# A change to a kernel

A Trainium2 kernel in raw Bass. Each change is traced through the code before it is run; then its result is given, and at the end why.

## The inputs

From the reference program:

~~~python
D_MODEL = 2048
BATCH = 1
SEQ = 128
DEPTH = 2
DEC_BATCH = 1
DEC_SEQ = 256
PAST_LEN = 128
GRID_W = 64
HEAD_DIM = 128
N_Q_HEADS = 12
N_KV_HEADS = 4
Q_PER_KV = N_Q_HEADS // N_KV_HEADS
ATTN_WIDTH = N_Q_HEADS * HEAD_DIM
KV_WIDTH = N_KV_HEADS * HEAD_DIM
WINDOW = 128
BLOCK = 128
ROPE_THETA = 10000.0
FOURIER_GROUPS = 4
FOURIER_WIDTH = D_MODEL // 4
FOURIER_GROUP_DIM = FOURIER_WIDTH // FOURIER_GROUPS
POOL_WINDOWS = (2, 4, 8, 16)
POOL_WIDTH = D_MODEL // 2
POOL_GROUP_DIM = POOL_WIDTH // len(POOL_WINDOWS)
SGU_HEADS = 4
SGU_WIDTH = D_MODEL // 2
SGU_GROUP_DIM = SGU_WIDTH // SGU_HEADS
SGU_CHUNK = 128
MIX_WIDTH = ATTN_WIDTH + FOURIER_WIDTH
IN_WIDTH = 2 * ATTN_WIDTH + 2 * KV_WIDTH + 2 * FOURIER_WIDTH
EVEN_SPLITS = (ATTN_WIDTH, ATTN_WIDTH + KV_WIDTH, ATTN_WIDTH + 2 * KV_WIDTH,
               2 * ATTN_WIDTH + 2 * KV_WIDTH, 2 * ATTN_WIDTH + 2 * KV_WIDTH + FOURIER_WIDTH)
N_ATTN_LAYERS = (DEPTH + 1) // 2
N_POOL_LAYERS = DEPTH // 2
EPS = 1e-6
def setup_inputs(seed: int = 0) -> dict:
    key = jax.random.key(seed)
    ks = jax.random.split(key, 18)
    f32 = jnp.float32
    nrm = lambda k, shp: jax.random.normal(k, shp, f32)
    d_inv = D_MODEL ** -0.5
    return {
        "x_prompt": nrm(ks[0], (BATCH, SEQ, D_MODEL)),
        "x_sample": nrm(ks[1], (DEC_BATCH, DEC_SEQ, D_MODEL)),
        "cache_k": nrm(ks[2], (DEC_BATCH, N_ATTN_LAYERS, PAST_LEN, N_KV_HEADS, HEAD_DIM)),
        "cache_v": nrm(ks[3], (DEC_BATCH, N_ATTN_LAYERS, PAST_LEN, N_KV_HEADS, HEAD_DIM)),
        "c": nrm(ks[4], (DEC_BATCH, D_MODEL)),
        "c_ctx": nrm(ks[5], (D_MODEL,)),
        "w_ada": nrm(ks[6], (DEPTH, D_MODEL, 3 * D_MODEL)) * (0.5 * d_inv),
        "b_ada": nrm(ks[7], (DEPTH, 3 * D_MODEL)) * 0.02,
        "norm_pre": 1.0 + 0.02 * nrm(ks[8], (DEPTH, D_MODEL)),
        "norm_post": 1.0 + 0.02 * nrm(ks[9], (DEPTH, D_MODEL)),
        "w_in": nrm(ks[10], (DEPTH, D_MODEL, IN_WIDTH)) * d_inv,
        "w_out": nrm(ks[11], (DEPTH, MIX_WIDTH, D_MODEL)) * (MIX_WIDTH ** -0.5),
        "attn_sink": 0.5 * nrm(ks[12], (N_ATTN_LAYERS, N_Q_HEADS)),
        "pool_w": nrm(ks[13], (N_POOL_LAYERS, len(POOL_WINDOWS), POOL_GROUP_DIM, POOL_GROUP_DIM)) * (POOL_GROUP_DIM ** -0.5),
        "pool_scale": 1.0 + 0.02 * nrm(ks[14], (N_POOL_LAYERS, POOL_WIDTH)),
        "sgu_norm": 1.0 + 0.02 * nrm(ks[15], (N_POOL_LAYERS, SGU_WIDTH)),
        "sgu_w": nrm(ks[16], (N_POOL_LAYERS, SGU_HEADS, SGU_CHUNK, SGU_CHUNK)) * (SGU_CHUNK ** -0.5),
        "sgu_b": 1.0 + 0.02 * nrm(ks[17], (N_POOL_LAYERS, SGU_HEADS, SGU_CHUNK)),
    }
def setup_inputs(seed=0):
    import zlib
    import numpy as np
    out = dict(_drawn_inputs(seed))
    spreads = {}
    factors = {'norm_pre': 2.951,
     'norm_post': 6.972,
     'attn_sink': 64.0,
     'pool_scale': 64.0,
     'sgu_norm': 58.352,
     'sgu_b': 61.271,
     'cache_k': 8.0,
     'cache_v': 8.0}
    for name, (base, spread) in spreads.items():
        noise = np.random.default_rng([zlib.crc32(name.encode()), seed]).standard_normal(out[name].shape)
        drawn = base * np.exp(spread * noise) if base else spread * noise
        out[name] = __import__('jax').numpy.asarray(drawn.astype(out[name].dtype))
    for name, factor in factors.items():
        out[name] = (out[name] * factor).astype(out[name].dtype)
    return out
~~~

## The kernel

This version passes the check below. Parts that the changes do not touch are left out, as marked.

~~~python
from contextlib import ExitStack
import concourse.bass as bass
from concourse import mybir
F32 = mybir.dt.float32
F32R = mybir.dt.float32r
BF16 = mybir.dt.bfloat16
ALU = mybir.AluOpType
ACT = mybir.ActivationFunctionType
AX = mybir.AxisListType
P = 128
D = 2048
TOKS = 3
NT = TOKS * P
KT = D // P
CW = 512
PIECES = 4
PIECE = D // PIECES
HEADS, KV_HEADS, HD = 12, 4, 128
Q_PER_KV = HEADS // KV_HEADS
ATT = HEADS * HD
EPS = 1e-6
SCALE = HD ** -0.5
WINDOWS = (2, 4, 8, 16)
GROUP = 256
HALF_F = P + 1
IN_CHUNKS = [
# ... lines 27 to 31 left out
N_IN = len(IN_CHUNKS[0])
N_OUT = D // CW
PER_LAYER = N_IN + N_OUT
CHUNKS = [(layer, kind, col) for layer in range(2)
          for kind, col in IN_CHUNKS[layer] + [("out", CW * j) for j in range(N_OUT)]]
NTH = [sum(x[:2] == CHUNKS[c][:2] for x in CHUNKS[:c]) for c in range(len(CHUNKS))]
ROPED = {"k": 0, "q": 1}
GATED = {"ga": 0, "gb": ATT, "gc": 0, "gd": 1024}
L1 = PER_LAYER
LAST = (L1 - 1,)
PAIRS = [(L1 + N_IN + 2 * n, L1 + N_IN + 2 * n + 1) for n in range(2)]
PAIR_OF = {c: p for p, pair in enumerate(PAIRS) for c in pair}
FIRST_PAIR, LAST_PAIR = PAIRS[0][0], len(PAIRS) - 1
PAIR_STEPS = 28
STEPS = [PAIR_STEPS if c in PAIR_OF else KT for c in range(len(CHUNKS))]
HALF_KT = KT // 2
UPS = HALF_KT // 2
PAIR_SEQ = [(op, u) for op in ("b11", "b21", "t1", "b22", "t2") for u in range(UPS)]
PAIR_SEQ += [("t3", 0), ("t3", 1), ("t4", 0), ("t3", 2), ("t3", 3), ("t4", 1), ("t4", 2), ("t4", 3)]
PAIR_SUMS = {"b11": (("W", "a1", True), ("X", "A11", True)), "b21": (("Z", "A12", True), ("W", "a2", False)),
             "t1": (("Y0", "H1", True),), "b22": (("V", "H5", True), ("Y1", "E", True)), "t2": (("X", "G", False),),
             "t3": (("V", "a1", False), ("S", "H3", True)), "t4": (("X", "A22", False),)}
PAIR_OUT = [(0, 0, "W", "b21"), (0, 1, "Z", "b21"), (1, 1, "Y1", "b22"), (1, 0, "V", "t3"), (1, 2, "S", "t3"),
            (0, 2, "X", "t4")]
KEPT_SUMS = (("X", "b11"), ("X", "t2"), ("S", "t3"))
KEEP_P1, KEEP_U2, KEEP_P7 = range(3)
JOINS = {1: 1, "rest": 2, 2: 3, 4: 4, 5: 5}
PAIR_END = (1, 0, 2)
END_ORDER = [(1, 0), (1, 1), (1, 2), (1, 3), (0, 0), (0, 1), (0, 2), (2, 0), (2, 1), (2, 2), (2, 3)]
LATE_SLOT = 3
X_PARTS = [(0, 6), (6, 12), (12, KT)]
TILE_KS = 6
TILE_ORDER = (1, 2, 0)
PLACE = {t: n for n, t in enumerate(TILE_ORDER)}
FINAL = TILE_ORDER[-1]
DIAG_KS = 4
SPLIT_KS = 3
TWO_ENGINES = (1, 2)
X_ORDER = [(TILE_ORDER[0], j) for j in (3, 0, 1, 2)] + [(t, j) for t in TILE_ORDER[1:] for j in (3, 0)]
X_ORDER += [(t, j) for j in (1, 2) for t in TILE_ORDER[1:]]
NTH_PIECE = {x: n for n, x in enumerate(X_ORDER)}
EARLY = D - PIECE
SHIFT_COL, SCALE_COL, GATE_COL = 0, 1, 2
BLOCKS = [(0, GATE_COL), (1, SCALE_COL), (1, SHIFT_COL), (1, GATE_COL)]
GATE_BLOCK = (0, 3)
SCALE_BLOCK, SHIFT_BLOCK = 1, 2
BIAS_ROW = {m: m for m in range(4)}
WEIGHT_ROW = {SCALE_BLOCK: 4, GATE_BLOCK[0]: 5, GATE_BLOCK[1]: 6}
GROUPS = 4
HALF_K = D // 2
WRING = 3
RAW = 4
OPEN_RAW = 2 * RAW
FIRST_RAW = 4
EXTRA_AT = 8
def first_slot(n):
    return n % FIRST_RAW if n < EXTRA_AT else (FIRST_RAW + n - EXTRA_AT) % (FIRST_RAW + 1)
def first_turn(n):
    return sum(first_slot(i) == first_slot(n) for i in range(n + 1))
FIRST = 3
GATE_AT = [(FIRST, s) for s in (10, 12, 14)]
GATE_AT += [(FIRST + 1, s) for s in (2, 4, 8, 10, 12, 14)] + [(FIRST + 2, s) for s in (4, 8, 10, 12, 14)]
GATE_AT += [(c, s) for c in range(FIRST + 3, FIRST + 6) for s in range(4, KT, 2)]
SHIFT_AT = [(FIRST + 6, 3 + 17 * n // 10) for n in range(2 * KT)]
DOT_BLOCKS = [(GATE_BLOCK[0], GATE_AT), (SHIFT_BLOCK, SHIFT_AT)]
DOT_TILES = [(m, j) for m, _ in DOT_BLOCKS for j in range(KT)]
NTH_TILE = {x: n for n, x in enumerate(DOT_TILES)}
DOT_SLOTS = 2
BEFORE_DFT = sum(c * KT + s < (FIRST + 4) * KT + KT - 2 for c, s in GATE_AT) // 2 + DOT_SLOTS
SCALE_AT = (7, 23, 39, 53, 67, 77, 89, 103)
LATE_LOADS = KT
VALUES_LAG = 2
KEPT, SPILLED = 0, (1, 2)
ROUNDS = KT // 2
STAGES = [[0], [1]] + [[2 * r, 2 * r + 1] for r in range(1, ROUNDS)]
STAGE_OF = {k: b for b, ks in enumerate(STAGES) for k in ks}
SLOTS = [2 * len(ks) for ks in STAGES]
VISITS = [2 if b < 3 else 1 for b in range(len(STAGES))]
PAIR = [SLOTS[b] // VISITS[b] for b in range(len(STAGES))]
def round_order(r):
    return (2, 0, 1) if r % 2 == 0 else (1, 0, 2)
OPENING = [(2, 0), (0, 0), (2, 1), (0, 1), (1, 0), (1, 1)]
OPENING += [(c, 2 * r + i) for r in range(1, ROUNDS) for c in round_order(r) for i in range(2)]
HALVES = [(c, r) for r in range(ROUNDS) for c in round_order(r)]
HALVES += [(c, h) for c in range(FIRST, len(CHUNKS)) for h in range(STEPS[c] // 2)]
NTH_HALF = {ch: n for n, ch in enumerate(HALVES)}
PAIR_HALF = NTH_HALF[FIRST_PAIR, 0]
def pair_half(p, op, u):
    return NTH_HALF[PAIRS[p][0], 0] + PAIR_SEQ.index((op, u))
def of_pair(half):
    c, h = HALVES[half]
    p = PAIR_OF[c]
    return (p, *PAIR_SEQ[half - NTH_HALF[PAIRS[p][0], 0]])
def w_slot(half):
    if half < PAIR_HALF:
        return half % WRING
    n = (half - PAIR_HALF) % (WRING + 1)
    return (PAIR_HALF + n) % WRING if n < WRING else LATE_SLOT
def w_before(half):
    return half - WRING if half < PAIR_HALF + WRING else half - WRING - 1
UNITS = [[(c, h)] for c, h in HALVES if c < FIRST]
UNITS += [[(c, h), (c, h + 1)] for c, h in HALVES if c >= FIRST and c not in PAIR_OF and h % 2 == 0]
NTH_UNIT = {ch: n for n, unit in enumerate(UNITS) for ch in unit}
STAYS = []
# ... lines 136 to 141 left out
NTH_STAY = {(c, k): n for n, (c, a, b) in enumerate(STAYS) for k in range(a, b + 1)}
def bank_set(c):
    return (c > 0) if c < FIRST else (c + 1) % 2
def head_units():
    return [(g, t, h) for g in range(HEADS // 4) for t in range(TOKS) for h in range(4)]
def timetable():
    at = {}
    def put(c, s, *entry):
        c, s = (c + s // KT, s % KT) if c not in PAIR_OF else (c + s // PAIR_STEPS, s % PAIR_STEPS)
        at.setdefault(("at", c, s), []).append(entry)
    def pre(c, *entry):
        at.setdefault(("pre", c), []).append(entry)
    def first(n, *entry):
        put(*OPENING[n], *entry)
    pre(0, "x_total")
    pre(0, "warm", OPENING[0][0], 14)
# ... lines 158 to 198 left out
    after = [NTH_HALF[L1, h] for h in range(2)]
# ... lines 200 to 240 left out
    put(L1, 1, "h_a", 2)
    put(L1, 1, "late_tile")
    put(L1, 1, "piece", FINAL, 1)
    put(L1, 1, "h_b", 2)
    put(L1, 1, "xn", 1, 1)
    put(L1, 3, "piece", TILE_ORDER[1], 2)
    put(L1, 3, "piece", FINAL, 2)
    put(L1, 4, "xn", 1, 2)
    put(L1, 6, "xn", 1, 3)
    for k in range(SPLIT_KS, KT):
        put(L1, k - 2 if k < 5 else k - 3, "h", 1, k)
    for c, (layer, kind, _) in enumerate(CHUNKS):
        nxt = c + 1
        if c in PAIR_OF:
            continue
        if kind == "out":
            for n in range(2):
                put(c, 3 + n, "gate_y", c, n)
            if c not in LAST:
                for t in range(TOKS):
                    put(nxt, t, "evac", c, t)
            continue
        step = {"k": 3, "q": 3, "vd": 2}.get(kind, 1)
        if c == KEPT:
            for t in range(TOKS):
                put(FIRST - 1, 14 + t // 2, "evac", c, t)
            continue
        if c == SPILLED[0]:
            first(-4, "evac", c, 1)
            first(-3, "turn", c, 0)
            first(-2, "evac", c, 2)
            first(-2, "turn", c, 1)
            put(FIRST, 0, "turn", c, 2)
            continue
        in_attention = False
        for t in range(TOKS):
            put(nxt, 2 * t + 1 if in_attention else step * t, "evac", c, t)
            if kind in ROPED:
                put(nxt, (step * t + 2) // 2 * 2 + 1, "turn", c, t)
            if kind == "vd":
                put(nxt, step * t + 1, "evac2", c, t)
                put(nxt, step * t + 5, "mix", c, t)
    begin = 4
    for n in range(HEADS * TOKS + VALUES_LAG):
        put(FIRST, begin + 2 * n, "attend", n)
        if 0 < n <= HEADS * TOKS:
            put(FIRST, begin + 2 * n, "turn_p", n - 1)
        if n < HEADS * TOKS:
            put(FIRST, begin + 2 * n, "exp", n)
    for g in range(HEADS // 4):
        put(FIRST, begin + 2 * (12 * g + 11) + 4, "denominator", g)
    for k in range(8):
        put(8, k, "o", 0, k)
        put(L1 + 5 + k // 4, 6 + k % 4, "o", 1, k)
        for layer in range(2):
            put(layer * L1 + N_IN, k + 1, "o", layer, 8 + k)
    for g in range(4):
        put(9, 3 + 3 * g, "dft_ctx", g)
        put(9, 4 + 3 * g, "dft_lat", g)
        put(9, 5 + 3 * g, "dft_ch", g)
        c, s = L1 + 1 + g // 2, 4 + 4 * (g % 2)
        for j in range(2):
            put(c, s + j, "pool", g, j)
            put(c, s + 2 + j, "pool_mix", g, j)
    for g in range(GROUPS):
        for i in range(2):
            put(FIRST, SCALE_AT[2 * g + i], "ada", g, i)
        put(FIRST, SCALE_AT[2 * g + 1] + 4, "ada_cols", g)
    for m, dots_at in DOT_BLOCKS:
        assert len(dots_at) == 2 * KT
        for n, (c, s) in enumerate(dots_at):
            put(c, s, "dot", m, n // 2, n % 2)
        put(c, s + 1, "mods", m)
    for i in range(LATE_LOADS):
        for n in range(4):
            put(L1 + 1, 2 * (4 * i + n) + 4 * (i // 8), "late_dot", i, n // 2, n % 2)
    put(L1 + 9, 5, "mods", GATE_BLOCK[1])
    put(10, 5, "mods", SCALE_BLOCK)
    pre(FIRST_PAIR, "round", PAIR_HALF + 2)
    pre(FIRST_PAIR, "split", PAIR_HALF + 2)
    put(L1 + 8, 8, "combine", "H3")
    for i, entry in ((9, "H1"), (10, "G"), (11, "E")):
        put(FIRST_PAIR, i, "combine", entry)
    for i, entry in ((11, "H1"), (13, "E"), (15, "H5"), (22, "G"), (34, "H3")):
        put(FIRST_PAIR, i, "round_combined", entry)
        put(FIRST_PAIR, i + 2, "split_combined", entry)
    for p, (c, _) in enumerate(PAIRS):
        for u in range(UPS):
            put(c, 19 + 2 * u, "sum", p, u)
        for i, n in ((8, 0), (14, 1), (10, 2)) if p else ((3, 0), (4, 1), (5, 2)):
            put(c, i, "pair_gate", p, n)
        put(c, 29, "pair_gate", p, 3)
        for i, n in ((9, KEEP_P1), (40, KEEP_U2), (50, KEEP_P7)):
            put(c, i, "keep", p, n)
        if p < LAST_PAIR:
            joins = (27, 1), (42, "rest"), (44, 2), (57, 4), (61, 5)
            squares = (22, 0), (31, 1), (47, 2), (52, 3), (60, 4), (64, 5)
            takes = (26, 0), (34, 1), (50, 2), (56, 3), (63, 4), (67, 5)
        else:
            joins = (27, 1), (41, "rest"), (42, 2), (51, 4)
            squares = (22, 0), (31, 1), (44, 2), (50, 3), (51, 4)
            takes = (26, 0), (34, 1), (46, 2), (52, 3), (53, 4)
        for what, steps in (("join", joins), ("square", squares), ("take", takes)):
            for i, n in steps:
                put(c, i, what, p, n)
    p, c = LAST_PAIR, PAIRS[-1][0]
    put(c, 14, "table_end")
    for i, t in ((35, 0), (36, 1)):
        put(c, i, "y_sum", t)
    put(c, 46, "y_end", 1)
    put(c, 47, "invert_end", 1)
    for i, j in ((47, 0), (48, 1), (50, 2), (50, 3)):
        put(c, i, "piece_end", 1, j)
    put(c, 52, "y_end", 0)
    put(c, 54, "invert_end", 0)
    put(c, 54, "piece_end", 0, 0)
    put(c, 55, "piece_end", 0, 1)
    put(c, 55, "scale_piece", 0, 3)
    pre(len(CHUNKS), "y_sum", 2)
    pre(len(CHUNKS), "join", p, 5)
    pre(len(CHUNKS), "square", p, 5)
    pre(len(CHUNKS), "piece_end", 0, 2)
    pre(len(CHUNKS), "take", p, 5)
    pre(len(CHUNKS), "y_end", 2)
    pre(len(CHUNKS), "invert_end", 2)
    for j in range(PIECES):
        pre(len(CHUNKS), "piece_end", 2, j)
    for layer, (c, s) in enumerate(((9, 6), (L1 + 9, 6))):
        put(c, s, "gate_turn", layer)
        put(c, s + 4, "gate_store", layer)
    return at
SIDE = {"first_ada", "first_cols", "h", "h_a", "h_b", "ada", "ada_cols", "gate_turn", "turn", "turn_p", "attend", "o", "dft_ctx", "dft_lat",
        "dft_ch", "pool", "pool_mix", "mix"}
def places():
    yield ("pre", 0)
    for c, s in OPENING:
        yield ("at", c, s)
    for c in range(FIRST, len(CHUNKS)):
        yield ("pre", c)
        for s in range(STEPS[c]):
            yield ("at", c, s)
    yield ("pre", len(CHUNKS))
def hybrid_step(nc, x_prompt, x_sample, x_turned, cond_cols, cond_flat, ada_first, first_cols, ada_tiles, ada_groups, ada_halves,
                mod_cols, w_in, w_out, cache_kt,
                cache_v, sink_units, pool_w, pool_scale, sgu_norm, sgu_wt, sgu_bt,
                identity, rope, window_mask, dft, pool_mats,
                y_prompt, y_sample, new_k, new_v):
    table = timetable()
    side = [e for p in places() for e in table.get(p, ()) if e[0] in SIDE]
    assert len(set(side)) == len(side)
    side_at, used = {}, [0, 0]
    last_ada = side.index(("first_ada", len(STAGES) - 1, VISITS[-1] - 1))
    attention = [n for n, e in enumerate(side) if e[0] == "attend"]
    b = 0
    for n, e in enumerate(side):
        if e[0] == "first_ada":
            b = 1
            if e[2]:
                side_at[e] = side_at["first_ada", e[1], 0]
                continue
        elif n < last_ada:
            b = 0
        elif attention[0] <= n <= attention[-1]:
            b = 0 if e[0] == "attend" else 1
        else:
            b = 1 - b
        side_at[e] = (b, used[b])
        used[b] += 1
    def opening_loads():
        yield from (("first_ada", 0, 0), ("first_ada", 0, 1), ("mm", 0), ("mm", 1))
        yield from (("first_ada", 1, 0), ("first_ada", 1, 1), ("mm", 2))
        yield from (("first_ada", 2, 0), ("first_ada", 2, 1), ("mm", 3), ("first_ada", 2, 2), ("first_ada", 2, 3))
        yield from (("mm", 4), ("mm", 5), ("first_ada", 3, 0))
        for b in range(3, len(STAGES)):
            for i in range(1, 4):
                yield ("mm", 3 * (b - 1) + i - 1)
                yield ("first_ada", b, i)
            if b + 1 < len(STAGES):
                yield ("first_ada", b + 1, 0)
# ... lines 420 to 440 left out
    OPEN_LOADS = sum(len(unit) == 1 for unit in UNITS)
# ... lines 442 to 451 left out
    with ExitStack() as ctx:
        place = [(nc.sbuf_base + 63) // 64 * 64]
        def tensor(name, shape, dt=F32, at=None):
            size = 4
            for n in shape:
                size *= n
            if at is None:
                at = place[0]
                place[0] += (size + 31) // 32 * 32
            return nc.alloc_sbuf_tensor_at(name, [P, *shape], dt, offset=at)
# ... lines 462 to 518 left out
        def in_area(name, shape, at):
            return tensor(name, shape, at=area + 4 * at)
# ... lines 521 to 556 left out
        gate_rows = nc.dram_tensor("gate_rows", (2, 2, D), F32).ap()
        cond_rows = nc.dram_tensor("cond_rows", (2, D), F32).ap()
        dot_slots = [dot_raw, dot_raw2]
        bank = [ctx.enter_context(nc.psum_tensor(f"bank{i}", [P, CW], F32)) for i in range(8)]
# ... lines 561 to 579 left out
        def acc(c, t):
            if c in PAIR_OF:
                p, role, _ = out_role[c, t]
                return bank[roles[p][role]]
            return bank[3 * bank_set(c) + t]
        def kept_place(p, n):
            i = 1 if n == KEEP_U2 else 0
            return kept_late[:, i, :] if p else mixed[:, i, D // 2:D // 2 + CW]
        full_of = {"H5": 0, "H3": 1, "H1": 2, "E": 3, "G": 4}
        nth_full = {"H3": 1, "H5": 2, "H1": 3, "G": 4, "E": 5}
        nth_combined = {"H1": 1, "E": 2, "H5": 3, "G": 4, "H3": 5}
        def combined(name, part):
            if name == "E":
                return o_low[:, part, :, 2 * P:NT]
            i = ("H1", "G", "H3").index(name)
            return h_op[:, part, 0:HALF_KT, i * P:(i + 1) * P]
        def combined_slice(name, part, j):
            if name == "H5":
                return h5_lo[j // 4][:, j % 4, :] if part else h5_hi[:, j, :]
            return combined(name, part)[:, j, :]
        def w_parts(half):
            i = w_slot(half)
            return (w_late[:, 0, :, :], w_late[:, 1, :, :]) if i == LATE_SLOT else (w_hi[:, i, :, :], w_lo[:, i, :, :])
        def sem(name):
            return ctx.enter_context(nc.semaphore(name))
# ... lines 605 to 642 left out
        lo_ready = sem("lo_ready")
# ... lines 644 to 678 left out
        vn_ready = sem("vn_ready")
        grown_a = [sem(f"grown_a{u}") for u in range(UPS)]
        grown_c = [sem(f"grown_c{u}") for u in range(UPS)]
        kept = sem("kept")
        joined = sem("joined")
        taken = sem("taken")
        t2_summed = sem("t2_summed")
        combined_full = sem("combined_full")
        combined_hi = sem("combined_hi")
# ... lines 688 to 691 left out
        def side_bank(e):
            return bank[6 + side_at[e][0]]
        def wait_full(eng, *e):
            eng.wait_ge(side_full[side_at[e][0]], side_at[e][1] + 1)
        def wait_free(eng, *e):
            eng.wait_ge(side_free[side_at[e][0]], side_at[e][1] + 1)
        def filled(ins, e):
            ins.then_inc(side_full[side_at[e][0]], 1)
        def freed(ins, e):
            ins.then_inc(side_free[side_at[e][0]], 1)
        def wait_acc(eng, c, t):
            if c in PAIR_OF:
                eng.wait_ge(taken, nth_take[c, t] + 1)
            elif CHUNKS[c][1] in ROPED:
                eng.wait_ge(roped_ready, nth_roped[c, t] + 1)
            else:
                if c in LAST:
                    t = PLACE[t]
                before = sum(CHUNKS[b][1] not in ROPED and bank_set(b) == bank_set(c) for b in range(c))
                eng.wait_ge(acc_free[bank_set(c)], TOKS * before + t + 1)
        def wait_chunk(eng, c):
            eng.wait_ge(mm_done, NTH_HALF[c, KT // 2 - 1] + 1)
        def wait_stage(eng, p, op):
            eng.wait_ge(mm_done, pair_half(p, op, UPS - 1) + 1)
        def wait_kept(eng, p, n):
            eng.wait_ge(kept, len(KEPT_SUMS) * p + n + 1)
        def wait_joined(eng, p, n):
            eng.wait_ge(joined, len(JOINS) * p + JOINS[n])
        def wait_tile(eng, c, t):
            if t != FINAL:
                eng.wait_ge(y_done, (TOKS - 1) * LAST.index(c) + PLACE[t] + 1)
            else:
                wait_chunk(eng, c)
        def wait_spilled(eng, n, t):
            eng.wait_ge(spilled, TOKS * n + t + 1)
        def wait_load(eng, *what):
            n = nth_load[what]
            if n < OPEN_LOADS:
                eng.wait_ge(open_in[n % OPEN_RAW], 16 * (n // OPEN_RAW + 1))
            else:
                n -= OPEN_LOADS
                eng.wait_ge(raw_in[n % RAW], 16 * (n // RAW + 1))
        def half_ahead(p):
            if p[0] == "at" and p[2] % 2 and not (p[1] in LAST and p[2] > KT - TILE_KS):
                half = NTH_HALF[p[1], p[2] // 2] + (3 if p[1] in PAIR_OF else 2)
                return half if half < len(HALVES) else None
        def pair_source(p, op, u):
            start = {"b21": "b21", "b22": "b22", "t3": "b22"}.get(op, "b11")
            return raw[:, pair_slot[p, start, u // 2], u % 2 * 2 * CW:(u % 2 + 1) * 2 * CW]
        def wait_pair_source(eng, p, op, u):
            if op[0] == "b":
                eng.wait_ge(raw_in[pair_slot[p, op, u // 2]], 16 * pair_turn[p, op, u // 2])
            elif op == "t3":
                eng.wait_ge(grown_c[u], 16 * (p + 1))
            elif op == "t2":
                eng.wait_ge(t2_summed, UPS * p + u + 1)
            else:
                eng.wait_ge(grown_a[u], 16 * (2 * p + ("t1", "t4").index(op) + 1))
        def half_source(half):
            if half >= PAIR_HALF:
                return pair_source(*of_pair(half))
            u = NTH_UNIT[HALVES[half]]
            n = nth_load["mm", u]
            if n < OPEN_LOADS:
                return open_raw[:, n % OPEN_RAW, :]
            i = UNITS[u].index(HALVES[half])
            return raw[:, n % RAW, i * 2 * CW:(i + 1) * 2 * CW]
        def wait_h(eng, layer, k):
            eng.wait_ge(h_ready, layer * KT + k + 1)
        def wait_piece(eng, t, j):
            eng.wait_ge(x_ready, NTH_PIECE[t, j] + 1)
        def nth_op(kind, layer, k):
            return 2 * KT * layer + (KT if kind == "o" else 0) + k
# ... lines 765 to 777 left out
        def gate_of(layer, k):
            kinds = (("ga", "gb"), ("gc", "gd"))[layer]
            col = k * P
            for c, (at_layer, kind, _) in enumerate(CHUNKS):
                if at_layer == layer and kind in kinds and GATED[kind] + CW * NTH[c] == col // CW * CW:
                    return c
        def sq_place(c, t):
            j = CHUNKS[c][2] // CW
            return {2: 3, 3: 2}.get(j, j) if t == TOKS - 1 else j
        block = ctx.enter_context(nc.Block())
        @block.sync
        def _(sp):
            for i, (a, b) in enumerate(X_PARTS):
                sp.dma_start(x_t[:, a:b, :], x_turned[:, a:b, :]).then_inc(x_in[i], 16)
            def wait_used(old):
                if old[0] == "mm":
                    sp.wait_ge(lo_ready, NTH_HALF[UNITS[old[1]][-1]] + 1)
                elif old[0] == "late":
                    sp.wait_ge(late_dotted, 4 * (old[1] + 1))
                elif old[2] % 2 == 0:
                    sp.wait_ge(ada_done, 2 * old[1] + old[2] // 2 + 1)
                else:
                    wait_full(sp, "ada", old[1], old[2] // 2)
            for what in loads:
                if what[0] == "first_ada":
# ... lines 803 to 811 left out
                    b, i = what[1:]
                    sp.dma_start(first_place[first_slot(n)], ada_first[sum(SLOTS[:b]) + i])\
                        .then_inc(first_raw_in[first_slot(n)], 16)
                    continue
# ... lines 816 to 839 left out
            for p, (c, _) in enumerate(PAIRS):
                layer, _, col = CHUNKS[c]
                for op in ("b11", "b21", "b22"):
                    for v in range(2):
# ... lines 844 to 846 left out
                        elif p:
                            sp.wait_ge(lo_ready, pair_half(p - 1, "t3" if op == "b11" else "t4", 2 * v + 1) + 1)
                        else:
                            wait_used(ring[len(ring) - RAW + 2 * (op == "b21") + v])
# ... lines 851 to 853 left out
            def store_piece(t, j):
                dst = y_prompt[0] if t == 0 else y_sample[0, (t - 1) * P:t * P, :]
                cols = slice(j * PIECE, (j + 1) * PIECE)
                sp.dma_start(dst[:, cols], x[:, t, cols]).then_inc(stored, 16)
            for n, (t, j) in enumerate(END_ORDER):
                sp.wait_ge(x_ready, len(X_ORDER) + n + 1)
                store_piece(t, j)
                if (t, j) == (2, 0):
                    sp.wait_ge(piece_added, 1)
                    store_piece(0, 3)
            sp.wait_ge(stored, 16 * TOKS * PIECES)
            sp.wait_ge(k_stored, 16)
            sp.wait_ge(v_stored, 16)
        @block.gpsimd
        def _(pool):
            pool.memset(cond[:, :, :], 0.0).then_inc(cleared, 1)
            pool.memset(eps[:, :], EPS).then_inc(cleared, 1)
            pool.memset(ones[:, :], 1.0).then_inc(cleared, 1)
            def load_tiles(first, last):
                for n in range(first, last):
                    m, j = DOT_TILES[n]
                    slot = n % DOT_SLOTS
                    if n >= DOT_SLOTS:
                        pool.wait_ge(dotted, 2 * (n - DOT_SLOTS + 1))
                    pool.dma_start(dot_slots[slot][:, :], ada_tiles[n // KT, j]).then_inc(dot_in[slot], 16)
            def load_half(i):
                if i == 0:
                    pool.wait_ge(x_crossed, TOKS)
                    pool.wait_ge(x_parts, 2 * TOKS)
                else:
                    pool.wait_ge(late_dotted, 4 * LATE_LOADS // 2)
                pool.dma_start(cond_half[:, :, :],
                               cond_rows[:, i * HALF_K:(i + 1) * HALF_K].partition_broadcast(P)).then_inc(half_in, 16)
            def load_pool_w(g):
                if g >= 2:
                    wait_full(pool, "pool_mix", g - 2, 1)
                pool.dma_start(pool_w_sb[:, g % 2, :, :],
                               pool_w[0, g].rearrange("(a p) n -> p a n", p=P))\
                    .then_inc(pool_w_in[g % 2], 16)
            pool.dma_start(ident[:, :], identity).then_inc(const_in, 16)
            pool.dma_start(first_c[:, :, :], first_cols).then_inc(first_in, 16)
            pool.dma_start(cond_fl[:, :], cond_flat).then_inc(cond_fl_in, 16)
            wait_h(pool, 0, 0)
            pool.dma_start(mod_c[:, :, :], mod_cols).then_inc(mod_in, 16)
            wait_full(pool, "first_ada", len(STAGES) - 1, 0)
            pool.dma_start(rope_sb[:, :, :, :], rope).then_inc(attn_in, 16)
            pool.dma_start(mask_sb[:, :, :], window_mask).then_inc(attn_in, 16)
            pool.dma_start(cache_k_sb[:, :, :], cache_kt).then_inc(attn_in, 16)
            pool.dma_start(cache_v_sb[:, :], cache_v).then_inc(attn_in, 16)
            pool.dma_start(sinks[:, :], sink_units.partition_broadcast(P)).then_inc(attn_in, 16)
            wait_spilled(pool, NTH_STAY[SPILLED[0], KT - 1], 0)
            pool.dma_start(new_k, partial[:, 0, 0, :]).then_inc(k_stored, 16)
            wait_acc(pool, v_chunk, 0)
            pool.dma_start(new_v, v_nat[:, 0, :]).then_inc(v_stored, 16)
            wait_h(pool, 0, KT - 1)
            load_tiles(0, DOT_SLOTS)
            pool.wait_ge(roped_ready, nth_roped[SPILLED[1], TOKS - 1] + 1)
            wait_full(pool, "turn", SPILLED[1], 0)
            pool.wait_ge(k_stored, 16)
            pool.wait_ge(cond_saved, 16)
            pool.dma_start(cond_sb[:, :, :], cond_rows.partition_broadcast(P)).then_inc(cond_rows_in, 16)
            load_tiles(DOT_SLOTS, BEFORE_DFT)
            wait_full(pool, "attend", len(units) + VALUES_LAG - 1)
            pool.dma_start(dft_sb[:, :], dft).then_inc(dft_in, 16)
            load_tiles(BEFORE_DFT, 2 * KT)
            pool.wait_ge(dotted, 2 * len(DOT_TILES))
            for t in range(TOKS):
                src = x_prompt[0] if t == 0 else x_sample[0, (t - 1) * P:t * P, :]
                pool.dma_start(x[:, t, :], src).then_inc(x_again, 16)
            wait_full(pool, "dft_ch", 3)
            pool.dma_start(pool_m[:, :], pool_mats).then_inc(pool_in, 16)
            pool.dma_start(pool_s[:, :], pool_scale.partition_broadcast(P)).then_inc(pool_in, 16)
            pool.dma_start(sgu_w_sb[:, :, :], sgu_wt).then_inc(pool_in, 16)
            pool.dma_start(sgu_b_sb[:, :], sgu_bt).then_inc(pool_in, 16)
            for g in range(2):
                load_pool_w(g)
            load_half(0)
            for g in range(2, 4):
                load_pool_w(g)
            wait_free(pool, "pool_mix", 3, 1)
            wait_free(pool, "pool_mix", 3, 0)
            pool.dma_start(sgu_n[:, :], sgu_norm.partition_broadcast(P)).then_inc(sgu_in, 16)
            load_half(1)
            def add_weights(p, op, u):
                source, side, low = {"t1": ("b11", 1, 0), "t3": ("b22", 1, 0), "t4": ("t2", 0, HALF_KT)}[op]
                pool.wait_ge(lo_ready, pair_half(p, source, u) + 1)
                layer, _, col = CHUNKS[PAIRS[p][side]]
                k = low + 2 * u
                pool.dma_start(pair_source(p, op, u), w_out[layer, col // CW][:, k * CW:(k + 2) * CW],
                               accum_op=ALU.add).then_inc((grown_c if op == "t3" else grown_a)[u], 16)
            for p in range(len(PAIRS)):
                for u in range(UPS):
                    add_weights(p, "t1", u)
                for u in range(UPS):
                    add_weights(p, "t3", u)
                for u in range(UPS):
                    add_weights(p, "t4", u)
            cols = slice(3 * PIECE, 4 * PIECE)
            pool.wait_ge(piece_scaled, 1)
            pool.tensor_tensor(x[:, 0, cols], x[:, 0, cols], mixed[:, 0, cols], ALU.add).then_inc(piece_added, 1)
        @block.tensor
        def _(pe):
            def operand(layer, kind, part, k, t):
                src = o_low if kind == "out" and k < 8 else h_op
                return src[:, part, k, t * P:(t + 1) * P]
            def tile_steps(c, t):
                layer, kind, _ = CHUNKS[c]
                out = acc(c, t)[:, :]
                for k in range(KT - TILE_KS, KT):
                    half = NTH_HALF[c, k // 2]
                    if k % 2 == 0:
                        pe.wait_ge(lo_ready, half + 1)
                    hi, lo = (w[:, k % 2, :] for w in w_parts(half))
                    pe.matmul(out, operand(layer, kind, 0, k, t), hi, start=False, stop=False)
                    pe.matmul(out, operand(layer, kind, 0, k, t), lo, start=False, stop=False)
                    last = pe.matmul(out, operand(layer, kind, 1, k, t), hi, start=False, stop=k == KT - 1)
                    if t == FINAL and k % 2:
                        last.then_inc(mm_done, 1)
                if t != FINAL:
                    last.then_inc(y_done, 1)
            def pair_operand(name, part, j):
                if name in nth_combined:
                    return combined_slice(name, part, j)
                k = j + (HALF_KT if name[-1] == "2" else 0)
                t = 0 if name[0] == "a" else int(name[1])
                return operand(1, "out", part, k, t)
            def pair_step(c, s):
                half = NTH_HALF[c, s // 2]
                p, op, u = of_pair(half)
                sums = PAIR_SUMS[op]
                if s % 2 == 0:
                    pe.wait_ge(lo_ready, half + 1)
                if len(sums) == 2:
                    work = [(sums[s % 2], j) for j in (2 * u, 2 * u + 1)]
                else:
                    work = [(sums[0], 2 * u + s % 2)]
                for (role, name, begins), j in work:
                    if j == 0:
                        if begins:
                            if holder[p, role][0] == "rest":
                                wait_joined(pe, *holder[p, role][::-1])
                            else:
                                wait_acc(pe, *holder[p, role])
                        else:
                            n = {("X", "t2"): KEEP_P1, ("X", "t4"): KEEP_U2}.get((role, op))
                            if n is not None:
                                wait_kept(pe, p, n)
                        if name in nth_combined:
                            pe.wait_ge(combined_ready, nth_combined[name])
                    if p == 0 and op in ("b11", "b21"):
                        wait_free(pe, "o", 1, j + (HALF_KT if op == "b21" else 0))
                    out = bank[roles[p][role]][:, :]
                    hi, lo = (w[:, j % 2, :] for w in w_parts(half))
                    pe.matmul(out, pair_operand(name, 0, j), hi, start=begins and j == 0, stop=False, skip_group_check=True)
                    pe.matmul(out, pair_operand(name, 0, j), lo, start=False, stop=False, skip_group_check=True)
                    last = pe.matmul(out, pair_operand(name, 1, j), hi, start=False, stop=j == HALF_KT - 1,
                                     skip_group_check=True)
                if s % 2:
                    last.then_inc(mm_done, 1)
            def k_step(c, k):
                if c in PAIR_OF:
                    pair_step(c, k)
                    return
                layer, kind, _ = CHUNKS[c]
                half = NTH_HALF[c, k // 2]
                if k == 0 and c == FIRST:
                    wait_acc(pe, KEPT, TOKS - 1)
                if k == 0 and c == FIRST + 1:
                    wait_spilled(pe, len(STAYS) - 1, TOKS - 1)
                if k == 0 and c > FIRST + 1:
                    wait_acc(pe, c - 2, TOKS - 1)
                begin, end = 0, KT - 1
# ... lines 1026 to 1058 left out
            def late_tile():
                half = NTH_HALF[L1, 0]
                out = acc(L1, FINAL)[:, :]
                for k in range(2):
                    wait_h(pe, 1, k)
                    hi, lo = (w[:, k, :] for w in w_parts(half))
                    pe.matmul(out, operand(1, "uc", 0, k, FINAL), hi, start=k == 0, stop=False)
                    pe.matmul(out, operand(1, "uc", 0, k, FINAL), lo, start=False, stop=False)
                    last = pe.matmul(out, operand(1, "uc", 1, k, FINAL), hi, start=False, stop=False)
                last.then_inc(mm_done, 1)
            def warm_products(c, count):
                pe.wait_ge(const_in, 16)
                if c > FIRST:
                    wait_acc(pe, c - 2, TOKS - 1)
                for _ in range(count):
                    pe.matmul(acc(c, TOKS - 1)[:, 0:P], ident[:, :], ident[:, :], start=True, stop=True)
            def column_x(i):
                pe.wait_ge(cleared, 3)
                pe.wait_ge(x_summed, i + 1)
                for t in range(TOKS):
                    last = pe.matmul(acc(KEPT, 0)[:, 2 * t:2 * t + 2], x_sums[:, i, t * P:(t + 1) * P], ones[:, 0:2],
                                     start=i == t == 0, stop=i == len(X_PARTS) - 1, skip_group_check=True)
                last.then_inc(x_totalled, 1)
            def spread_x():
                for t in range(TOKS):
                    pe.wait_ge(x_inverted, t + 1)
                    last = pe.matmul(acc(KEPT, 1)[:, t * P:(t + 1) * P], ones[:, :], x_diag[:, t, :],
                                     start=True, stop=True)
                last.then_inc(x_spread, 1)
# ... lines 1088 to 1269 left out
        def _(act):
            own = [0]
            def then_own(ins):
                own[0] += 1
                ins.then_inc(act_own, 1)
                act.wait_ge(act_own, own[0])
            def round_half(half):
                if half >= PAIR_HALF:
                    wait_pair_source(act, *of_pair(half))
                else:
                    wait_load(act, "mm", NTH_UNIT[HALVES[half]])
                if half == PAIR_HALF + WRING:
                    act.wait_ge(late_dotted, 4 * LATE_LOADS)
                elif half >= WRING:
                    act.wait_ge(mm_done, w_before(half) + 1)
                src = half_source(half)
                act.activation(w_parts(half)[0].rearrange("p k n -> p (k n)"), src, ACT.Copy).then_inc(hi_ready, 1)
            def norm_x():
                for i, (a, b) in enumerate(X_PARTS):
                    act.wait_ge(x_in[i], 16)
                    act.activation(x_sq[:, a:b, :], x_t[:, a:b, :], ACT.Square).then_inc(x_squared, 1)
                act.activation(junk[:, 0:1], eps[:, :], ACT.Sqrt)
                act.wait_ge(x_totalled, len(X_PARTS))
                act.activation(stat[:, 6, :], acc(KEPT, 0)[:, 0:2 * TOKS].rearrange("p (t n) -> p t n", n=2)[:, :, 0],
                               ACT.Sqrt, scale=1.0 / D, bias=eps[:, :]).then_inc(x_root, 1)
            def norm_piece(j):
                act.wait_ge(diag_ready, PLACE[TOKS - 1] + 1)
                wait_piece(act, TOKS - 1, j)
                cols = slice(j * PIECE, (j + 1) * PIECE)
                act.activation(mixed[:, TOKS - 1, cols], x[:, TOKS - 1, cols], ACT.Copy,
                               scale=stat[:, 7, TOKS - 1:TOKS]).then_inc(xn_act, 1)
            def square_y(c, t):
                n = TOKS * nth_out[c] + (PLACE[t] if c in LAST else t)
                j = CHUNKS[c][2] // CW
                if n:
                    act.wait_ge(y_squared, n)
                if c in LAST:
                    wait_tile(act, c, t)
                else:
                    wait_chunk(act, c)
                act.activation(y_junk, acc(c, t)[:, :], ACT.Square, accum_out=sq[:, t, j:j + 1])\
                    .then_inc(y_squared, 1)
            def square_pair(p, i):
                side, t, _, op = PAIR_OUT[i]
                c = PAIRS[p][side]
                act.wait_ge(y_squared, TOKS * N_OUT + nth_take[c, t])
                if i in JOINS:
                    wait_joined(act, p, i)
                else:
                    wait_stage(act, p, op)
                act.activation(y_junk, acc(c, t)[:, :], ACT.Square,
                               accum_out=sq[:, t, sq_place(c, t):sq_place(c, t) + 1]).then_inc(y_squared, 1)
            def keep_values(e):
                g, t, i = units[e[1] - VALUES_LAG]
                h = 4 * g + i
                return act.activation(mixed[:, t, h * HD:(h + 1) * HD], side_bank(e)[:, NT:NT + HD], ACT.Copy)
            def part(e):
# ... lines 1327 to 1395 left out
                elif what == "round_combined":
                    act.wait_ge(combined_full, nth_full[e[1]])
                    act.activation(h5_hi[:, :, :] if e[1] == "H5" else combined(e[1], 0), o_full[:, full_of[e[1]], :, :], ACT.Copy).then_inc(combined_hi, 1)
                elif what == "keep":
                    p, n = e[1:]
# ... lines 1401 to 1407 left out
                elif what == "pair_gate":
# ... lines 1409 to 1415 left out
                    elif n == 0:
                        wait_acc(act, FIRST_PAIR - 1, TOKS - 1)
                        act.wait_ge(gate_stored, 16 * (layer + 1))
                    act.dma_start(ada_row[:, :] if n == 2 else silu[:, n_cond, :],
# ... lines 1420 to 1429 left out
                elif what == "table_end":
                    act.wait_ge(y_squared, TOKS * N_OUT + len(PAIR_OUT) * LAST_PAIR)
                    then_own(act.activation(junk[:, 0:1], eps[:, :], ACT.Sqrt))
                elif what == "y_end":
# ... lines 1434 to 1587 left out
        def _(dve):
            own = [0]
            def then_own(ins):
                own[0] += 1
                ins.then_inc(dve_own, 1)
                dve.wait_ge(dve_own, own[0])
            def split_half(half):
                dve.wait_ge(hi_ready, half + 1)
                src = half_source(half)
                hi, lo = (w.rearrange("p k n -> p (k n)") for w in w_parts(half))
                dve.tensor_tensor(lo, src, hi.bitcast(F32), ALU.subtract).then_inc(lo_ready, 1)
            def weigh_row(product, tile, cond_row, total):
                return dve.scalar_tensor_tensor(out=product, in0=tile, scalar=1.0, in1=cond_row,
                                                op0=ALU.mult, op1=ALU.mult, accum_out=total)
            def norm_piece(j):
                cols = slice(j * PIECE, (j + 1) * PIECE)
                for t in range(TOKS - 1):
                    wait_piece(dve, t, j)
                    dve.tensor_scalar(mixed[:, t, cols], x[:, t, cols], stat[:, 7, t:t + 1], None, ALU.mult)\
                        .then_inc(xn_ready, 1)
            def y_mix(c, t):
                n_cond = min(t, 1)
                dve.wait_ge(gate_in[n_cond], 16 * (nth_out[c] + 1))
                dve.wait_ge(y_squared, TOKS * nth_out[c] + PLACE[t] + 1)
                col = CHUNKS[c][2]
                dve.tensor_tensor(mixed[:, t, col:col + CW], acc(c, t)[:, :], silu[:, n_cond, :], ALU.mult)\
                    .then_inc(acc_free[bank_set(c)], 1)
            def add_piece(t, j):
                cols = slice(j * PIECE, (j + 1) * PIECE)
                dve.scalar_tensor_tensor(out=x[:, t, cols], in0=mixed[:, t, cols], scalar=stat[:, 3, t:t + 1],
                                         in1=x[:, t, cols], op0=ALU.mult, op1=ALU.add).then_inc(x_ready, 1)
            def invert_y(layer, t):
                if layer:
                    wait_acc(dve, PAIRS[-1][t < 2], t)
                else:
                    wait_acc(dve, LAST[0], t)
                dve.wait_ge(y_root, TOKS + PAIR_END.index(t) + 1 if layer else PLACE[t] + 1)
                then_own(dve.reciprocal(stat[:, 3, t:t + 1], stat[:, 2, t:t + 1]))
            def residual_end(t):
                invert_y(0, t)
                dve.wait_ge(x_again, 16 * TOKS)
                add_piece(t, PIECES - 1)
            def rest_of_mean(t):
                dve.wait_ge(x_parts, 2 * (PLACE[t] + 1))
                dve.wait_ge(x_crossed, PLACE[t] + 1)
                inverse, mean = stat[:, 3, t:t + 1], stat[:, 12, t:t + 1]
                then_own(dve.tensor_scalar(mean, stat[:, 10, t:t + 1], inverse, stat[:, 11, t:t + 1], ALU.mult, ALU.add))
                then_own(dve.tensor_scalar(mean, mean, inverse, stat[:, 9, t:t + 1], ALU.mult, ALU.add))
                dve.tensor_scalar(mean, mean, 0.0, EPS, ALU.max, ALU.add).then_inc(x_var, 1)
# ... lines 1637 to 1663 left out
            def part(e):
# ... lines 1665 to 1718 left out
                    def both(row):
                        return first_c[:, row, ks].unsqueeze(2).to_broadcast([P, n_, 2])
# ... lines 1721 to 1785 left out
                    def both(row):
                        return mod_c[:, row, :].unsqueeze(1).to_broadcast([P, 2, KT])
# ... lines 1788 to 1841 left out
                elif what == "combine":
# ... lines 1843 to 1856 left out
                    ins.then_inc(combined_full, 1)
                elif what == "split_combined":
                    dve.wait_ge(combined_hi, nth_combined[e[1]])
                    full = o_full[:, full_of[e[1]], :, :]
                    if e[1] == "H5":
                        for i in range(2):
                            ks = slice(4 * i, 4 * i + 4)
# ... lines 1864 to 1866 left out
                    else:
                        dve.tensor_tensor(combined(e[1], 1), full, combined(e[1], 0).bitcast(F32), ALU.subtract)\
                            .then_inc(combined_ready, 1)
                elif what == "sum":
                    p, u = e[1:]
                    wait_pair_source(dve, p, "b22", u)
                    dve.wait_ge(lo_ready, pair_half(p, "t1", u) + 1)
                    grown = pair_source(p, "t2", u)
                    dve.tensor_tensor(grown, grown, pair_source(p, "b22", u), ALU.add).then_inc(t2_summed, 1)
                elif what == "join":
                    p, n = e[1:]
# ... lines 1878 to 2095 left out
    def cos_sin(n):
        a = 2 * np.pi * (np.outer(np.arange(n), np.arange(n)) % n) / n
        return np.cos(a) / np.sqrt(n), np.sin(a) / np.sqrt(n)
# ... lines 2099 to 2103 left out
    def pool(length, window):
        at = np.arange(length)
        lo, hi = np.clip(at - window // 2, 0, length), np.clip(at + window // 2, 0, length)
        src = np.arange(length)[:, None]
        return ((src >= lo) & (src < hi)) / (hi - lo) - (src == at)
# ... lines 2109 to 2115 left out
def kernel(x_prompt, x_sample, cache_k, cache_v, c, c_ctx, w_ada, b_ada, norm_pre, norm_post, w_in, w_out,
# ... lines 2117 to 2120 left out
    def block(m):
        layer, third = BLOCKS[m]
        return a["w_ada"][layer, :, D * third:D * (third + 1)]
    def columns(row):
        return row.reshape(KT, P).T
    def tiles(m):
        return block(m).T.reshape(KT, P, D)
    def groups(m):
        w = block(m).reshape(GROUPS, KT // GROUPS, P, GROUPS, CW)
        return w.transpose(3, 0, 2, 1, 4).reshape(GROUPS, GROUPS, P, D)
    def halves(m):
        w = block(m).T.reshape(KT // 2, 2, P, 2, HALF_K)
        return w.transpose(3, 0, 2, 1, 4).reshape(2, KT // 2, P, D)
    def packed_chunks(w):
        layers, _, cols = w.shape
        return w.reshape(layers, KT, P, cols // CW, CW).transpose(0, 3, 2, 1, 4).reshape(layers, cols // CW, P, KT * CW)
    def packed_stage(b):
        ks, width = KT // SLOTS[b], P * len(STAGES[b])
        thirds = a["w_ada"][0].reshape(SLOTS[b], ks, P, 3, D)[:, :, :, [SCALE_COL, SHIFT_COL]]
        cols = thirds[..., STAGES[b][0] * P:STAGES[b][0] * P + width]
        return cols.transpose(0, 2, 1, 3, 4).reshape(SLOTS[b], P, D)
# ... lines 2142 to 2170 left out
    for name, v in arrays.items():
        v = np.ascontiguousarray(v)
        feed[f"in_{name}"] = v
        aps[name] = nc.dram_tensor(f"in_{name}", v.shape, mybir.dt.from_np(v.dtype), kind="ExternalInput").ap()
    for name, shape in outs.items():
        aps[name] = nc.dram_tensor(f"out_{name}", shape, F32, kind="ExternalOutput").ap()
# ... lines 2177 to 2182 left out
~~~

## The check

Each version is built for the chip and then run in the instruction-level simulator with its race detector on. The run must end, and the outputs must be finite and agree with the reference within bounds. A version can fail by a data race, a semaphore race, a deadlock, NaN or inf, wrong values, a read of memory that it has not written, or a refusal by the build. The simulator fills memory that was never written with NaN and refuses most reads of bytes that still belong to an earlier tile.

## Change 1, to the kernel above

~~~diff
--- before.py
+++ after.py
@@ -323,10 +323,10 @@
         put(FIRST_PAIR, i, "combine", entry)
     for i, entry in ((11, "H1"), (13, "E"), (15, "H5"), (22, "G"), (34, "H3")):
         put(FIRST_PAIR, i, "round_combined", entry)
-        put(FIRST_PAIR, i + 2, "split_combined", entry)
+        put(FIRST_PAIR, i + (3 if entry == "H5" else 2), "split_combined", entry)
     for p, (c, _) in enumerate(PAIRS):
         for u in range(UPS):
-            put(c, 19 + 2 * u, "sum", p, u)
+            put(c, 19 + (1 if p < LAST_PAIR else 0) + 2 * u, "sum", p, u)
         for i, n in ((8, 0), (14, 1), (10, 2)) if p else ((3, 0), (4, 1), (5, 2)):
             put(c, i, "pair_gate", p, n)
         put(c, 29, "pair_gate", p, 3)
@@ -937,6 +937,8 @@
             def add_weights(p, op, u):
                 source, side, low = {"t1": ("b11", 1, 0), "t3": ("b22", 1, 0), "t4": ("t2", 0, HALF_KT)}[op]
                 pool.wait_ge(lo_ready, pair_half(p, source, u) + 1)
+                if op == "t3":
+                    pool.wait_ge(t2_summed, p * UPS + u + 1)
                 layer, _, col = CHUNKS[PAIRS[p][side]]
                 k = low + 2 * u
                 pool.dma_start(pair_source(p, op, u), w_out[layer, col // CW][:, k * CW:(k + 2) * CW],
~~~

### Trace

1. Hunks, in order.
   - `split_combined` for H5 moves from place 17 to 18 of FIRST_PAIR. It touches o_full[2], h5_hi, h5_lo and `combined_ready`.
   - `sum` for pair 0 moves from 19+2u to 20+2u; pair 1 keeps 19+2u. It touches the raw slots of b11 and b22, and `t2_summed`.
   - `add_weights` gains a wait on `t2_summed` for op t3, before the accumulating DMA into the b22 slot.

2. Numbering. UPS = 8/2 = 4. PAIR_SEQ gives b11 halves 0-3, b21 4-7, t1 8-11, b22 12-15, t2 16-19, t3 at 20, 21, 23, 24, and t4 at 22, 25, 26, 27. `half_ahead` at odd s prepares half s//2+3, so b22 u is rounded and split at place 19+2u, t1 u at 11+2u, t2 u at 27+2u. The new sums sit at 20, 22, 24, 26, all below PAIR_STEPS = 28, so `put` wraps none of them.

3. H5: does its count still match? `nth_combined` is H1 1, E 2, H5 3, G 4, H3 5. The splits now come at 13, 15, 18, 24, 36, which is the same order. The rounds at 11, 13, 15, 22, 34 are untouched, so `combined_hi` still reaches 3 before the H5 split.

4. H5: can PE wait on it while DVE waits on PE? H5 is first used by `("V", "H5", True)` of b22, at PE step 24, under `pe.wait_ge(combined_ready, nth_combined[name])`. Between 17 and 18 DVE has only the split of half 11, whose rounding waits `w_before(11) + 1`, the finish of half 7 (PE step 15). Steps 16-23 are t1 and need H1 alone. No cycle.

5. H5: can o_full[2] be overwritten, or h5_lo read, in the added interval? PE reads h5_lo only after the count. The only DVE signal that now precedes the split is lo_ready of half 11. Its printed uses are the matmuls of t1 u=3 and the sum's own wait `pair_half(p, "t1", u) + 1`; Pool's t3 waits for half 12 or later, after place 18. The overlays of o_full and h5_lo lie in left-out lines and are not guessed at.

6. Sum, pair 0: does the move open a race with t3? The sum reads `pair_source(p, "b22", u)`, and t3 accumulates into that same slice, since start is "b22" for both. Pool waited only for lo_ready of b22 u, raised by the split at 19+2u. With the sum at 20+2u, that split is issued before the sum, so the old wait would not cover the read. The new line `pool.wait_ge(t2_summed, p * UPS + u + 1)` does: for p=0, u=0 it needs 1; u=3 needs 4; p=1, u=0 needs 5; p=1, u=3 needs 8. Each sum increments by 1 on completion, in that order on DVE alone, so the value names exactly that sum. The DMA is issued by Pool after the wait, which is the ordering the Trainium skill prescribes for accumulating DMAs, whose destination is read and later written with nothing holding it.

7. Sum's write: `grown` is the b11 slice, holding t1 data. `dve.wait_ge(lo_ready, pair_half(p, "t1", u) + 1)` follows the split of t1 u, itself behind `hi_ready`, so both readers of t1 have ended. For u=0 that is half 8, split at 11; for u=3 half 11, split at 17. The t2 round waits `t2_summed, UPS * p + u + 1`; DVE's own split of t2 follows `hi_ready`, so its same-engine read is ordered by semaphores too.

8. Deadlock on Pool? Pool's order is t1 0-3, t3 0-3, t4 0-3 per pair. Sum u needs the b22 load and t1, never t3 or t4. DVE reaches place 26 before any t3 round: t3 u=0 is half 20, at place 35. T2 u=0 is rounded at 27, after the last sum at 26. Of pair 0's squares, the `take` at 26 needs only the square at 22, and it does not need Pool's t3. For pair 1 the sums come no later than before, so its waits 5-8 are met.

9. Slot reuse: pair 1's b11 load waits lo_ready of t3 u=2v+1 of pair 0. T3 follows `grown_c`, which now follows the sum, so the sum's wait on `raw_in` for b22 cannot be met by a later load's increments. The b21 load waits lo_ready of t4, after t2 was read, hence after the sum's write. Both orders are held.

10. Values: the sum still reads b22 before t3 grows it, and t2 is still (b11+t1 weights)+b22. No operand, shape or engine changes.

11. Forecast: a pass is expected. The riskiest access is the delayed sum's read of the b22 slot against Pool's t3 accumulation, closed by `pool.wait_ge(t2_summed, p * UPS + u + 1)`. Remaining doubt lies in the left-out overlays of o_full and h5_lo.

Verdict before the run: it passes the check (chance of passing: 94 in 100).

### Result

The version passed the check.

## Why change 1 passed

A near version failed with a data race:

~~~text
RaceCondition: Single-core race (core 0)
WRITE(raw_68) without proper synchronization with prior op READ(raw_68) which is DVE instruction #867, but this WRITE is only synchronized with DVE instructions through #866. The current op is SDMA packets on SWDGE queue 0 (qPoolDynamic) engines 0,1,2,3,4,5,6,7,8,9,10,11,12,13,14,15 (#63 on engine 0).
Prior Instruction I-10034 : DVE TensorTensor wait:S[lo_ready]>=201 out=[dt.float32@raw_68_set:[[8192, 128], [1, 1024]]] in=[dt.float32@raw_68_set:[[8192, 128], [1, 1024]], dt.float32@raw_68_set+4096:[[8192, 128], [1, 1024]]] op=AluOpType.add  update:S[t2_summed]++1
[cut]
~~~

From that version to this one:

~~~diff
--- before.py
+++ after.py
@@ -938,4 +938,6 @@
                 source, side, low = {"t1": ("b11", 1, 0), "t3": ("b22", 1, 0), "t4": ("t2", 0, HALF_KT)}[op]
                 pool.wait_ge(lo_ready, pair_half(p, source, u) + 1)
+                if op == "t3":
+                    pool.wait_ge(t2_summed, p * UPS + u + 1)
                 layer, _, col = CHUNKS[PAIRS[p][side]]
                 k = low + 2 * u
~~~

The riskiest place is the b22 slice that both `sum` and the t3 `add_weights` touch. `sum` for pair 0 now sits at 20+2u, while the split of b22 u, prepared through `half_ahead`, stays at 19+2u. Pool's `pool.wait_ge(lo_ready, pair_half(p, source, u) + 1)` therefore covers the split but not the `sum` after it. The added `pool.wait_ge(t2_summed, p * UPS + u + 1)` closes this: `sum` alone, in order on DVE, raises `t2_summed` by 1 as it finishes, so the waits are 1 to 4 for pair 0 and 5 to 8 for pair 1.

The near version lacks only that wait. Its message names DVE #867, a TensorTensor add that updates `t2_summed`, so it is a `sum`. The unsynchronized SWDGE write to `raw_68` is ordered only through #866, likely the b22 split. The deciding rule comes from the code and the message: a wait on an earlier DVE instruction's increment does not order a later one.

The kernel before the change had only the `lo_ready` wait, with `sum` and split in one place. There the sum was likely issued first; the lines that order a place are left out. The build and simulator run passed; chip: not run.

The trace in hindsight. The forecast was right. Step 6 decided it, with waits 1, 4, 5 and 8 correct, and the near run confirms its claim that the old wait "would not cover the read". One phrase there goes too far: "the ordering the Trainium skill prescribes". The Trainium skill's page "DMA: Bandwidth & Descriptors" says to wait for the earlier DMA's semaphore, and here the earlier access is a DVE read, so the order rests on the code's semaphore. Step 8's "needs only the square at 22" rests on the left-out `take` body, and step 9's slot sharing on the left-out `pair_slot`. Steps 1 and 5 are false in naming `o_full[2]` for H5: `full_of` gives H5 index 0, and index 2 is H1's. The passing run settles, for the simulator, the open doubt on the overlays of `o_full` and `h5_lo`.

To carry over. When a read is moved later on its engine past the instruction whose increment a DMA waits on before overwriting the bytes, check that the DMA also waits on something that shows the moved read complete, such as an increment of the moved read itself or of a later compute instruction of that engine.
